# A change to a kernel

A Trainium2 kernel in raw Bass. Each change is traced through the code before it is run; then its result is given, and at the end why.

## The inputs

From the reference program:

~~~python
D_MODEL = 2048
BATCH = 1
SEQ = 256
DEPTH = 2
HEAD_DIM = 128
N_HEADS = D_MODEL // HEAD_DIM
H_DIFF = N_HEADS // 4
H_FOX = (N_HEADS - H_DIFF) // 2
H_DIL = N_HEADS - H_FOX - H_DIFF
DIFF_QK_DIM = HEAD_DIM // 2
DIFF_V_DIM = HEAD_DIM
DIL_PATTERNS = ((128, 1), (512, 4), (2048, 16))
Q_BLOCK = 128
NUM_BUCKETS = 32
MAX_DISTANCE = 2048
D_FF = 4 * D_MODEL
N_MOD = 6
RMS_EPS = 1e-6
FOX_QKV = 3 * H_FOX * HEAD_DIM
DIL_QKV = 3 * H_DIL * HEAD_DIM
DIFF_QK = 4 * H_DIFF * DIFF_QK_DIM
DIFF_V = H_DIFF * DIFF_V_DIM
P_IN = FOX_QKV + H_FOX + DIL_QKV + DIFF_QK + DIFF_V
SPLIT_IDX = [FOX_QKV, FOX_QKV + H_FOX, FOX_QKV + H_FOX + DIL_QKV, FOX_QKV + H_FOX + DIL_QKV + DIFF_QK]
kernel_name = "hybrid_fox_dilated_diff_adaln"
_drawn_inputs = setup_inputs
def setup_inputs(seed: int = 0) -> dict:
    key = jax.random.key(seed)
    ks = jax.random.split(key, 18)
    f32 = jnp.float32
    nrm = lambda k, shape, s: jax.random.normal(k, shape, f32) * s
    return {
        "x": nrm(ks[0], (BATCH, SEQ, D_MODEL), 1.0),
        "c": nrm(ks[1], (BATCH, D_MODEL), 1.0),
        "w_ada": nrm(ks[2], (DEPTH, D_MODEL, N_MOD * D_MODEL), 0.5 * D_MODEL ** -0.5),
        "b_ada": nrm(ks[3], (DEPTH, N_MOD * D_MODEL), 0.02),
        "norm1_g": 1.0 + nrm(ks[4], (DEPTH, D_MODEL), 0.05),
        "w_in": nrm(ks[5], (DEPTH, D_MODEL, P_IN), D_MODEL ** -0.5),
        "b_forget": 2.0 + nrm(ks[6], (DEPTH, H_FOX), 0.5),
        "lambda_q1": nrm(ks[7], (DEPTH, DIFF_QK_DIM), 0.1),
        "lambda_k1": nrm(ks[8], (DEPTH, DIFF_QK_DIM), 0.1),
        "lambda_q2": nrm(ks[9], (DEPTH, DIFF_QK_DIM), 0.1),
        "lambda_k2": nrm(ks[10], (DEPTH, DIFF_QK_DIM), 0.1),
        "diff_subln_g": 1.0 + nrm(ks[11], (DEPTH, DIFF_V_DIM), 0.05),
        "w_out": nrm(ks[12], (DEPTH, D_MODEL, D_MODEL), D_MODEL ** -0.5),
        "norm2_g": 1.0 + nrm(ks[13], (DEPTH, D_MODEL), 0.05),
        "w_mlp1": nrm(ks[14], (DEPTH, D_MODEL, D_FF), D_MODEL ** -0.5),
        "w_mlp2": nrm(ks[15], (DEPTH, D_FF, D_MODEL), D_FF ** -0.5),
        "rel_table": nrm(ks[16], (NUM_BUCKETS, H_DIL + H_DIFF), 0.5),
        "final_norm_g": 1.0 + nrm(ks[17], (D_MODEL,), 0.05),
    }
def setup_inputs(seed=0):
    import zlib
    import numpy as np
    out = dict(_drawn_inputs(seed))
    spreads = {}
    factors = {'lambda_q1': 3.587,
     'lambda_k1': 5.643,
     'lambda_q2': 8.0,
     'lambda_k2': 7.144,
     'diff_subln_g': 4.45}
    for name, (base, spread) in spreads.items():
        noise = np.random.default_rng([zlib.crc32(name.encode()), seed]).standard_normal(out[name].shape)
        drawn = base * np.exp(spread * noise) if base else spread * noise
        out[name] = __import__('jax').numpy.asarray(drawn.astype(out[name].dtype))
    for name, factor in factors.items():
        out[name] = (out[name] * factor).astype(out[name].dtype)
    return out
~~~

## The kernel

This version passes the check below. Parts that the changes do not touch are left out, as marked.

~~~python
from contextlib import ExitStack
import math
import numpy as np
import concourse.bass as bass
from concourse import mybir
F32 = mybir.dt.float32
F32R = mybir.dt.float32r
ALU = mybir.AluOpType
ACT = mybir.ActivationFunctionType
AX_X = mybir.AxisListType.X
P = 128
D = 2048
S = 256
DEPTH = 2
TB = S // P
KT = D // P
HD = 128
H_FOX, H_DIL, H_DIFF = 6, 6, 4
DQK = 64
D_FF = 4 * D
# ... lines 21 to 24 left out
NB = H_DIL + H_DIFF
# ... lines 26 to 28 left out
RING = 4
GROUPS = 48
FF0 = 16
PART = 1024
# ... lines 33 to 38 left out
NORM_BANKS = (4, 5, 2, 3, 6, 7, 4, 5)
B_T, B_Y, B_M = 4, 6, 7
TILES_0, TILES_1 = [1] * 8, [2] * 4 + [0] * 4
TILES_B = [[1] * 6 + [0] * 2, [1] * 6 + [0] * 2, [1] * 4 + [0] * 4]
TILES_11 = [1] * 6 + [0] * 2
TILES_OUT = [1] * 10 + [0] * 2 + [1] * 16 + [0] * 4
# ... lines 45 to 50 stand in the diff
             + [(j, k) for j in (2, 3) for k in range(CH)])
def lam_init(layer):
    return 0.8 - 0.6 * math.exp(-0.3 * layer)
def shape_constants():
    dist = np.arange(-(P - 1), 2 * P)
# ... lines 56 to 68 left out
    kinds = np.zeros((2, NB), np.float32)
# ... lines 70 to 77 left out
def trunk(nc, x, c, w_ada, b_ada, norm1_g, w_in, b_forget, lambda_q1, lambda_k1, lambda_q2, lambda_k2,
          diff_subln_g, w_out, norm2_g, w_mlp1, w_mlp2, rel_table, final_norm_g,
          hot, kinds, causal, tri, ident, flip, out):
    with ExitStack() as ctx:
# ... lines 82 to 84 left out
        def sem(name):
            return ctx.enter_context(nc.semaphore(name))
        x_res = sb("x_res", [P, TB, D])
# ... lines 88 to 90 left out
        ada_raw = sb("ada_raw", [P, 4, PART])
        ada_acc = sb("ada_acc", [P, 2, PART])
        w_raw = sb("w_raw", [P, RING, 2, N])
        w_hi, w_lo = sb("w_hi", [P, RING, 2, N], F32R), sb("w_lo", [P, RING, 2, N], F32R)
        area = sb("area", [P, 7168])
        bias = sb("bias", [P, NB, S])
        ident_sb, tri_sb = sb("ident_sb", [P, P]), sb("tri_sb", [P, P])
        causal_sb = sb("causal_sb", [P, S])
        ones, minus = sb("ones", [P, S]), sb("minus", [H_FOX, P])
        cols = sb("cols", [P, 80])
# ... lines 101 to 106 left out
        ssq, ssum, msq, rstd = sb("ssq", [P, TB, 2]), sb("ssum", [P, TB]), sb("msq", [P, TB]), sb("rstd", [P, TB])
# ... lines 108 to 112 left out
        ps = ctx.enter_context(nc.psum_tensor("ps", [P, 8, 512], F32))
        qkv = area[:, 0:3072].rearrange("p (g t n) -> p g t n", g=3, t=TB)
        q_t, k_t = area[:, 3072:3584], area[:, 3584:4096]
        z = area[:, 4096:5632].rearrange("p (m n) -> p m n", n=384)
        f_row = area[:, 5376:5632]
        f_one = area[:, 4864:5376].rearrange("p (a n) -> p a n", a=2)
        pair_bias = f_one
        p_t = area[:, 5632:6400].rearrange("p (a n) -> p a n", a=2)
        y32 = area[:, 6400:6912]
        fx, fa, fe, fl, fm, lf = (area[0:H_FOX, 3072 + S * n:3072 + S * (n + 1)] for n in range(6))
        u_tok = area[:, 4096:5120].rearrange("p (t n) -> p t n", t=TB)
        u32 = area[:, 5120:6144].rearrange("p (b n) -> p b n", b=2)
        gated = area[:, 0:1024].rearrange("p (t n) -> p t n", t=TB)
        squares = area[:, 1024:2560], area[:, 2560:3072]
        xn = area[:, 4096:6144].rearrange("p (b t n) -> p b t n", b=2, t=TB)
        h32 = area[:, 6144:7168].rearrange("p (b n) -> p b n", b=2)
        final_g = ada_acc[:, :, :].rearrange("p s n -> p (s n)")
        hot_sb = area[0:34, 0:383]
        by_dist = area[0:NB, 1792:2175]
        flip_sb = area[:, 640 + 16:640 + 16 + P]
        flipped = area[:, 4096 + 512:4096 + 512 + NB * S].rearrange("p (h j) -> p h j", h=NB)
        rows_sb = area[0:80, 512:640]
        table_sb = area[0:34, 640:650]
        lam_sb = area[:, 1024:1536].rearrange("p (a l d) -> p a l d", a=4, l=DEPTH)
        lam_junk = area[:, 1536:1792].rearrange("p (a d) -> p a d", a=4)
        w_landed = [sem(f"w_landed{s}") for s in range(RING)]
        w_rounded = sem("w_rounded")
        w_split = sem("w_split")
# ... lines 141 to 146 stand in the diff
        mod_out = sem("mod_out")
        out_act = sem("out_act")
        out_dve = sem("out_dve")
        gated_done = sem("gated_done")
        x_first = sem("x_first")
        sq_done = sem("sq_done")
        stat_sum, stat_ms, stat_rstd = sem("stat_sum"), sem("stat_ms"), sem("stat_rstd")
        gsc_done = sem("gsc_done")
        xn_done = sem("xn_done")
        xt_done = sem("xt_done")
        h_even, h_odd = sem("h_even"), sem("h_odd")
        h_rounded, h_split = sem("h_rounded"), sem("h_split")
        wf_landed, wf_rounded, wf_split = sem("wf_landed"), sem("wf_rounded"), sem("wf_split")
        f_logits, f_x, f_a, f_e, f_l, f_min, f_log = (sem(k) for k in (
            "f_logits", "f_x", "f_a", "f_e", "f_l", "f_min", "f_log"))
        f_turned, f_tok, f_sums, f_copied, f_masked = (sem(k) for k in (
            "f_turned", "f_tok", "f_sums", "f_copied", "f_masked"))
        qk_turned, qk_copied = sem("qk_turned"), sem("qk_copied")
        scored, z_done, exp_done, rden_done, rlam_done, first_scaled, p_done = (sem(k) for k in (
            "scored", "z_done", "exp_done", "rden_done", "rlam_done", "first_scaled", "p_done"))
        p_turned, p_copied, y_done, y_hi, y_lo = (sem(k) for k in ("p_turned", "p_copied", "y_done", "y_hi", "y_lo"))
        ysq_done, yms_done, yrs_done, yn_done, yn_turned, y32_done = (sem(k) for k in (
            "ysq_done", "yms_done", "yrs_done", "yn_done", "yn_turned", "y32_done"))
        relu_done, relu_turned, u32_done, u_rounded, u_split = (sem(k) for k in (
            "relu_done", "relu_turned", "u32_done", "u_rounded", "u_split"))
        s_const, s_rows, s_x, s_lam, s_small, s_fin = (sem(k) for k in (
            "s_const", "s_rows", "s_x", "s_lam", "s_small", "s_fin"))
        fill_done, rows_turned, cols_done = sem("fill_done"), sem("rows_turned"), sem("cols_done")
        bias_mm, dist_mm, dist_out, dist_saved, flipped_in, bias_out, lam_dot, lam_exp, lam_diff, lam_done = (sem(k) for k in (
            "bias_mm", "dist_mm", "dist_out", "dist_saved", "flipped_in", "bias_out", "lam_dot", "lam_exp", "lam_diff", "lam_done"))
        bias_taken, stood, stood_pool = sem("bias_taken"), sem("stood"), sem("stood_pool")
        y_final, s_out = sem("y_final"), sem("s_out")
        scratch = nc.dram_tensor("bias_by_distance", (NB, 383), F32).ap()
        blocks = bass.AP(tensor=scratch.tensor, offset=scratch.offset, ap=[[1, P], [383, NB], [1, S]])
        def tiles0(l):
            return START_TILES + l * (OWN_TILES + START_TILES)
        def chunk_no(l, g):
            return CH * (GROUPS * l + g)
        W_IN_GROUPS, GATED = 12, 20
        block = ctx.enter_context(nc.Block())
        @block.sync
        def _(sp):
            def load_chunk(q, s, sources):
                sp.wait_ge(w_split, q + 1)
# ... lines 191 to 197 stand in the diff
                for c in range(loaded, CH):
                    load_chunk(q + c, c % RING, sources(c))
                    counts, first, tile = before if c < 4 else tiles
                    at = c + 4 if c < 4 else c - 4
                    for n in range(first + sum(counts[:at]), first + sum(counts[:at + 1])):
# ... lines 203 to 210 left out
            def dil_kv(wi, i):
                return two(wi, COL_DIL + H_DIL * HD + S * i, COL_DIL + 2 * H_DIL * HD + S * i)
            none = ([0] * 8, 0, None)
            sp.dma_start(rows_sb[0:16, :], c.rearrange("b (k p) -> (b k) p", p=P)).then_inc(s_rows, 16)
            sp.dma_start(rows_sb[16:48, :], norm1_g.rearrange("l (k p) -> (l k) p", p=P)).then_inc(s_rows, 16)
# ... lines 216 to 222 stand in the diff
            sp.dma_start(flip_sb, flip).then_inc(s_const, 16)
            sp.dma_start(table_sb[0:NUM_BUCKETS, :], rel_table).then_inc(s_const, 16)
            sp.dma_start(table_sb[NUM_BUCKETS:NUM_BUCKETS + 2, :], kinds).then_inc(s_const, 16)
            for n, v in enumerate((lambda_q1, lambda_k1, lambda_q2, lambda_k2)):
                for l in range(DEPTH):
                    sp.dma_start(lam_sb[:, n, l, :], v[l:l + 1, :].to_broadcast([P, DQK])).then_inc(s_lam, 16)
            for l in range(DEPTH):
                sp.dma_start(sub_raw[:, l:l + 1], diff_subln_g[l].rearrange("(p a) -> p a", a=1)).then_inc(s_small, 16)
                sp.dma_start(bf[:, l:l + 1], b_forget[l].rearrange("(p a) -> p a", a=1)).then_inc(s_small, 16)
            for t in range(TB):
                sp.dma_start(x_res[:, t, :], x[0, t * P:(t + 1) * P, :]).then_inc(s_x, 16)
            for t in range(4, START_TILES):
# ... lines 235 to 241 stand in the diff
                if t == 16:
                    sp.wait_ge(dist_saved, 16)
                    sp.dma_start(flipped, blocks).then_inc(flipped_in, 16)
            for l in range(DEPTH):
                wi = w_in[l].rearrange("(k p) n -> p k n", p=P)
                wo = w_out[l].rearrange("(k p) n -> p k n", p=P)
# ... lines 248 to 253 stand in the diff
                def triple(i, qk, qv):
                    tile = lambda n: load_tile(l, t0 + 16 + 16 * i + n, n, 3 * D + PART * i)
                    q = chunk_no(l, 2) + 3 * CH * i
                    group(q, dil_kv(wi, i), none, (TILES_B[0], 0, tile))
                    group(q + CH, qk, (TILES_B[0], 0, tile), (TILES_B[1], 6, tile))
                    group(q + 2 * CH, qv, (TILES_B[1], 6, tile), (TILES_B[2], 12, tile))
                with sp.Fori(0, 2) as i:
                    triple(i, fox_qk(wi, i + 1), fox_v_dil_q(wi, i + 1))
                triple(2, two(wi, COL_DIFF, COL_DIFF + 512), two(wi, COL_DIFF + S, COL_DIFF + 1024))
                def tile_c(n):
                    load_tile(l, t0 + 64 + n, n % 16, (2 * D if n < 16 else 4 * D) + PART)
                group(chunk_no(l, 11), two(wi, COL_DIFF + 512 + S, COL_DIFF + 1024 + S), none, (TILES_11, 0, tile_c))
                tiles_c = TILES_11 + TILES_OUT
                for s, (j, k) in enumerate(OUT_ORDER):
                    load_chunk(chunk_no(l, 12) + s, s % RING, [(0, N, wo[:, 2 * k:2 * k + 2, N * j:N * j + N])])
                    for n in range(sum(tiles_c[:s + 4]), sum(tiles_c[:s + 5])):
                        tile_c(n)
                def quarter(f, before, counts, tile):
                    for j in range(8):
                        if j < 4:
                            src = lambda c: [(0, N, w1[:, 2 * c:2 * c + 2, bass.ds(D * f + N * j, N)])]
                        else:
                            src = lambda c: [(0, N, w2[:, bass.ds(KT * f + 2 * c, 2), N * (j - 4):N * (j - 3)])]
                        group(chunk_no(l, FF0) + 8 * CH * f + CH * j, src,
                              (counts[j - 1], sum(map(sum, counts[:j - 1])), tile) if j else before,
# ... lines 279 to 285 left out
            sp.wait_ge(mod_summed, PARTS)
            sp.dma_start(final_g, final_norm_g.rearrange("(a n) -> a n", a=1).to_broadcast([P, D])).then_inc(s_fin, 16)
            for n in range(4 * TB):
                t, j = n % TB, n // TB
                sp.wait_ge(y_final, n + 1)
                sp.dma_start(out[0, t * P:(t + 1) * P, N * j:N * j + N], x_res[:, t, N * j:N * j + N]).then_inc(s_out, 16)
            sp.wait_ge(s_out, 16 * 4 * TB)
        @block.gpsimd
        def _(pool):
            pool.sem_inc(w_split, RING)
            pool.sem_inc(w_used, RING)
            pool.sem_inc(a_done, 4)
            pool.sem_inc(u_split, 2)
            pool.sem_inc(y_lo, 1)
# ... lines 300 to 303 left out
            def start_part(n, slot, free, layer, col):
                if free is not None:
                    pool.wait_ge(mod_summed, free)
                    pool.sem_inc(stood_pool, 1)
                pool.memset(ada_acc[:, slot, :], 0.0).then_inc(acc_zeroed, 1)
                pool.wait_ge(acc_zeroed, n + 1)
                pool.dma_start(ada_acc[0:1, slot, :], b_ada[layer:layer + 1, bass.ds(col, PART)]).then_inc(acc_bias[slot], 16)
# ... lines 311 to 341 left out
        def _(act):
            def round_chunk(q, s, turn):
                act.wait_ge(w_landed[s], 32 * turn)
                act.wait_ge(w_used, q + 1)
                act.activation(w_hi[:, s], w_raw[:, s], ACT.Copy).then_inc(w_rounded, 1)
# ... lines 347 to 356 left out
            def mod_column(n, dst):
                act.wait_ge(mod_summed, n + 1)
                act.activation(dst, ps[:, B_M, 0:8], ACT.Copy).then_inc(mod_out, 1)
            def mod_row(n, col):
                act.wait_ge(mod_summed, n + 1)
                act.activation(gate[:, bass.ds(col, N)], ps[:, B_Y, :], ACT.Copy)
                act.activation(gate[:, bass.ds(col + N, N)], ps[:, B_M, :], ACT.Copy).then_inc(mod_out, 1)
            def qkv_out(l, g, slot, bank):
                act.wait_ge(w_used, RING + CH * GROUPS * l + CH * g + CH)
                act.activation(qkv[:, slot, 0, :], ps[:, bank, :], ACT.Copy)
                act.activation(qkv[:, slot, 1, :], ps[:, bank + 1, :], ACT.Copy).then_inc(out_act, 1)
            def qk_copy(pair, scale):
                act.wait_ge(qk_turned, pair + 1)
                act.activation(q_t, ps[:, B_T, :], ACT.Copy, scale=scale)
                act.activation(k_t, ps[:, B_T + 1, :], ACT.Copy).then_inc(qk_copied, 1)
            def exps(pair, maps):
                act.wait_ge(z_done, pair + 1)
                for m in range(maps):
                    for b in range(TB):
                        r = z[:, m, P * b:P + 2 * P * b]
                        last = act.activation(r, r, ACT.Exp, scale=-1.0, bias=low[:, 2 * m + b:2 * m + b + 1],
                                              accum_out=den[:, 2 * m + b:2 * m + b + 1])
                last.then_inc(exp_done, 1)
            def p_copy(pair):
                act.wait_ge(p_turned, pair + 1)
                act.activation(p_t[:, 0, :], ps[:, B_T, 0:384], ACT.Copy)
                act.activation(p_t[:, 1, :], ps[:, B_T + 1, 0:384], ACT.Copy).then_inc(p_copied, 1)
# ... lines 384 to 387 left out
            def y_squares(pair):
                act.wait_ge(y_done, pair + 1)
                for m in range(4):
                    last = act.activation(y32[:, m * P:(m + 1) * P], ps[:, B_Y, m * P:(m + 1) * P], ACT.Square,
                                          accum_out=yss[:, m:m + 1])
                last.then_inc(ysq_done, 1)
            def y_gain(l, n, k):
                act.wait_ge(yn_turned, n + 1)
                act.activation(y32, ps[:, B_M, :], ACT.Copy, scale=sub_col[:, l:l + 1]).then_inc(y32_done, 1)
                act.wait_ge(y32_done, n + 1)
                act.activation(u_hi[:, k:k + 2, :], y32.rearrange("p (a n) -> p a n", a=2), ACT.Copy).then_inc(y_hi, 1)
            def squares_ahead(n, groups):
                act.wait_ge(out_dve, groups)
                for t in range(TB):
                    if t:
                        act.wait_ge(sq_done, 4 * n + 1)
                    act.activation(squares[0], x_res[:, t, 0:3 * N], ACT.Square, accum_out=ssq[:, t, 0:1]).then_inc(sq_done, 1)
            def squares_rest(n, firsts, groups):
                for t in range(TB):
# ... lines 407 to 410 left out
                    act.wait_ge(sq_done, 4 * n + 2 + t)
                    act.activation(squares[1], x_res[:, t, 3 * N:D], ACT.Square, accum_out=ssq[:, t, 1:2]).then_inc(sq_done, 1)
            def build_h(n):
                act.wait_ge(gsc_done, n + 1)
                for u in range(8):
                    if u % 2 == 0:
# ... lines 417 to 419 left out
                        for a in range(2):
                            k = 2 * u + a
                            last = act.activation(h32[:, 0, a * S:(a + 1) * S], ps[:, NORM_BANKS[u], a * S:(a + 1) * S],
                                                  ACT.Identity, scale=gsc[:, k:k + 1], bias=mods[:, n % 2, 0, k:k + 1])
# ... lines 424 to 427 left out
                    act.activation(h_hi[:, 2 * u:2 * u + 2, :], h32[:, u % 2, :].rearrange("p (a n) -> p a n", a=2),
                                   ACT.Copy).then_inc(h_rounded, 1)
            act.wait_ge(rows_turned, 1)
            act.activation(cols[:], ps[:, B_T, 0:80], ACT.Copy).then_inc(cols_done, 1)
            act.wait_ge(lam_dot, 1)
            act.activation(lam_e[:], lam_s[:], ACT.Exp).then_inc(lam_exp, 1)
            act.wait_ge(dist_mm, 1)
            act.activation(by_dist, ps[0:NB, 0, 0:383], ACT.Copy).then_inc(dist_out, 1)
            for h in range(0, NB, 2):
                act.wait_ge(bias_mm, h // 2 + 1)
                act.activation(bias[:, h:h + 2, :], ps[:, h // 2 % 4, :].rearrange("p (a n) -> p a n", a=2), ACT.Copy)\
                   .then_inc(bias_out, 1)
            act.wait_ge(s_x, 32)
            act.wait_ge(fill_done, 1)
            for t in range(TB):
                act.activation(area[:, D * (t + 1):D * (t + 2)], x_res[:, t, :], ACT.Square, accum_out=ssq[:, t, 0:1])\
                   .then_inc(sq_done, 2)
            for n in range(4):
                if n == 3:
                    for s in range(RING):
                        round_chunk(s, s, 1)
                mod_column(n, mods[:, 0, n // 2, 8 * (n % 2):8 * (n % 2) + 8])
            for l in range(DEPTH):
                n0, pair0, last_layer = tiles0(l) // 16, PAIRS * l, l == DEPTH - 1
                if l:
                    squares_ahead(2 * l, GATED * l - 1)
                    squares_rest(2 * l, GATED * l, GATED * l)
                build_h(2 * l)
                def round_forget():
                    act.wait_ge(wf_landed, 16 * (l + 1))
                    act.activation(wf_hi[:], wf_raw[:], ACT.Copy).then_inc(wf_rounded, 1)
                def log_forget():
# ... lines 460 to 464 left out
                    act.activation(fl, fe, ACT.Ln, bias=1.0).then_inc(f_l, 1)
                group(l, 0, {0: round_forget, 7: log_forget}, lambda: qkv_out(l, 0, 0, PAIR_A))
                def forget_tokens():
                    act.wait_ge(f_turned, l + 1)
                    act.activation(lf_tok[:].rearrange("p t h -> p (t h)"), ps[:, B_M, 0:TB * H_FOX], ACT.Copy).then_inc(f_tok, 1)
                def forget_copy():
                    act.wait_ge(f_sums, l + 1)
                    act.activation(f_row[0:H_FOX, :], ps[0:H_FOX, B_M, 0:S], ACT.Copy).then_inc(f_copied, 1)
# ... lines 473 to 498 left out
                def quarter(first, i):
                    f = i + (4 * l + first)
                    for j in range(8):
                        def squared():
                            for b in range(2):
# ... lines 504 to 506 left out
                                act.activation(u32[:, b, :], ps[:, B_T + b, :], ACT.Square).then_inc(u32_done, 1)
                                act.wait_ge(u32_done, u + 1)
                                k = 4 * (j - 1) + 2 * b
                                act.activation(u_hi[:, k:k + 2, :], u32[:, b, :].rearrange("p (a n) -> p a n", a=2),
                                               ACT.Copy).then_inc(u_rounded, 1)
                        def relu():
                            act.wait_ge(w_used, 8 * CH * i + (RING + chunk_no(l, FF0) + 8 * CH * first + CH * (j + 1)))
# ... lines 514 to 517 left out
                        if j in (3, 6) and first == 0:
                            side[1 if j == 6 else 2] = lambda: mod_row(n0 + 5 + j // 3, PART * (j // 6))
# ... lines 520 to 523 left out
                        group(l, 8 * i + (FF0 + 8 * first + j), side, relu if j < 4 else lambda: None,
                              last=last_layer and first == 2 and j == 7 and isinstance(i, int) and i == 1)
# ... lines 526 to 532 left out
                        quarter(2, i)
            squares_ahead(2 * DEPTH, GATED * DEPTH - 1)
            squares_rest(2 * DEPTH, GATED * DEPTH, GATED * DEPTH)
        @block.vector
        def _(dve):
# ... lines 538 to 548 stand in the diff
                for n in range(4 if last else CH):
                    if n == 7:
                        take_out()
                    split_chunk(CH * GROUPS * l + CH * g + (n + 4), n % RING)
                    for m in range(sum(counts[:n]), sum(counts[:n + 1])):
# ... lines 554 to 558 left out
            def logits(pair, kind, heads, maps):
                dve.wait_ge(scored, pair + 1)
                dve.sem_inc(stood, 1)
                for m in range(maps):
                    head = m % 2
                    for b in range(TB):
                        cols_ = slice(P * b, P + 2 * P * b)
                        add = (causal_sb[:, (1 - b) * P:S] if kind == "fox" else
                               pair_bias[:, head, (1 - b) * P:S] if kind == "dil" else bias[:, heads + head, (1 - b) * P:S])
# ... lines 568 to 580 left out
            def diff_weights(l, pair, n):
# ... lines 582 to 592 left out
                for m in range(2):
                    for b in range(TB):
                        at = slice(P * b, P + 2 * P * b)
                        last = dve.scalar_tensor_tensor(out=z[:, m, at], in0=z[:, 2 + m, at],
# ... lines 597 to 615 left out
            def add_gated(d, used, bank, col):
                dve.wait_ge(w_used, RING + used)
# ... lines 618 to 626 left out
            def norm_stats(n):
                dve.wait_ge(sq_done, 4 * n + 4)
                dve.tensor_tensor(ssum[:], ssq[:, :, 0], ssq[:, :, 1], ALU.add).then_inc(stat_sum, 1)
                dve.wait_ge(stat_sum, n + 1)
                dve.tensor_scalar(msq[:], ssum[:], 1.0 / D, EPS, ALU.mult, ALU.add).then_inc(stat_ms, 1)
# ... lines 632 to 640 left out
            def gain_scale(n, parts):
                dve.wait_ge(mod_out, parts)
# ... lines 643 to 661 left out
            def norm(n, parts):
                gain_scale(n, parts)
# ... lines 664 to 677 left out
            dve.wait_ge(s_small, 16 * 2 * DEPTH)
            for l in range(DEPTH):
                dve.tensor_scalar(neglam[:, l:l + 1], lam_d[:, l:l + 1], -lam_init(l), None, ALU.add)
                dve.tensor_scalar(sub_col[:, l:l + 1], sub_raw[:, l:l + 1], 1.0 - lam_init(l), None, ALU.mult)\
                   .then_inc(lam_done, 1)
# ... lines 683 to 696 stand in the diff
                nothing = lambda: None
                if l:
                    norm(2 * l, n0)
                else:
                    gain_scale(0, n0)
# ... lines 702 to 708 left out
                def forget_logits():
                    dve.wait_ge(f_logits, l + 1)
                    dve.tensor_scalar(fx, ps[0:H_FOX, B_M, 0:S], bf[:, l:l + 1], None, ALU.add).then_inc(f_x, 1)
# ... lines 712 to 717 left out
                tile_a = lambda m: sum_tile(t0, m, 0, in0 + 1)
                group(l, 0, TILES_0, tile_a, {0: split_forget, 7: lambda: (forget_logits(), forget_logs())}, nothing)
                group(l, 1, TILES_1, lambda m: tile_a(8 + m), {}, nothing)
                with dve.Fori(0, 3) as i:
                    def tile_b(first):
                        return lambda m: sum_tile(16 * i + (t0 + 16), first + m, 1, i + (in1 + 1))
# ... lines 724 to 729 left out
                    def take_bias():
                        dve.tensor_copy(pair_bias, bias[:, bass.ds(2 * i, 2), :]).then_inc(bias_taken, 1)
# ... lines 732 to 755 left out
                for s in range(32):
                    if s == 14:
                        dve.wait_ge(mod_out, n0 + 1)
# ... lines 759 to 761 left out
                    if s == 24:
                        dve.wait_ge(mod_out, n0 + 5)
# ... lines 764 to 772 left out
                def quarter(f0, i):
                    f = i + (4 * l + f0)
                    for j in range(8):
# ... lines 776 to 781 left out
                        def add_up():
                            if j in (4, 6) and f0 == 0:
                                dve.wait_ge(mod_out, n0 + 5 + j // 2)
# ... lines 785 to 791 left out
                        elif f0 == 2 and not last_layer:
                            counts = TILES_NEXT
                            slot, k0 = j // 4, 4 * (j % 4)
# ... lines 795 to 812 left out
            for n in range(4 * TB):
                t, j = n % TB, n // TB
                dve.scalar_tensor_tensor(out=x_res[:, t, N * j:N * j + N], in0=x_res[:, t, N * j:N * j + N],
# ... lines 816 to 818 left out
        def _(pe):
            def multiply(q, s, k, hi, lo, bank, first, last):
                pe.wait_ge(w_split, RING + q + 1)
                for a in range(2):
                    for t in range(TB):
# ... lines 824 to 827 left out
                        mm = pe.matmul(o, x_hi, w_lo[:, s, a, :], start=False, stop=last and a == 1)
                mm.then_inc(w_used, 1)
            def group(q, hi, lo, bank, side={}, ahead={}):
                for c in range(CH):
                    if c in ahead:
                        ahead[c]()
                    multiply(q + c, c % RING, c, hi, lo, bank, c == 0, c == CH - 1)
# ... lines 835 to 848 stand in the diff
            def turn_piece(n, s, parts):
                pe.wait_ge(xn_done, 4 * n + s + 1)
                if s == 2:
                    pe.wait_ge(mod_out, parts)
                if s == 3:
                    pe.wait_ge(h_even, 4 * n + 1)
                    pe.wait_ge(h_odd, 4 * n + 1)
                for u in range(2):
                    for a in range(2):
                        for t in range(TB):
                            col = (2 * u + a) * P
                            mm = pe.transpose(ps[:, NORM_BANKS[2 * s + u], a * S + t * P:a * S + (t + 1) * P],
                                              xn[:, s % 2, t, col:col + P], ident_sb[:])
                    mm.then_inc(xt_done, 1)
            def need_h(n):
                return {c: (lambda c=c: pe.wait_ge(h_split, 8 * n + c + 1)) for c in range(CH)}
            def turn_qk(pair, outs, q, k):
                pe.wait_ge(out_act, outs)
                for b, (slot, col) in enumerate((q, k)):
                    for a in range(2):
                        for t in range(TB):
                            mm = pe.transpose(ps[:, B_T + b, a * S + t * P:a * S + (t + 1) * P],
                                              qkv[:, slot, t, col + a * HD:col + (a + 1) * HD], ident_sb[:])
                mm.then_inc(qk_turned, 1)
            def score(pair, kind, parts, fox_pairs=None):
                pe.wait_ge(qk_copied, pair + 1)
                pe.wait_ge(y_lo, pair + 1)
                pe.wait_ge(mod_out, parts)
                if kind == "fox":
                    pe.wait_ge(f_masked, fox_pairs)
                for a in range(2):
                    for b in range(TB):
                        keys = P * (b + 1)
                        o = ps[:, B_Y + a, P * b:P * b + keys]
                        mm = pe.matmul(o, q_t[:, a * S + b * P:a * S + (b + 1) * P], k_t[:, a * S:a * S + keys],
                                       start=True, stop=kind != "fox")
                        if kind == "fox":
                            pe.matmul(o, f_one[0:H_FOX, a, b * P:(b + 1) * P], ones[0:H_FOX, 0:keys], start=False, stop=False)
                            mm = pe.matmul(o, minus[:, :], f_one[0:H_FOX, a, 0:keys], start=False, stop=True)
                mm.then_inc(scored, 1)
            def score_diff(pair, parts):
                pe.wait_ge(qk_copied, pair + 1)
                pe.wait_ge(y_lo, pair + 1)
                pe.wait_ge(mod_out, parts)
                for a in range(2):
                    for m in range(2):
                        r = slice(DQK * m, DQK * (m + 1))
                        for b in range(TB):
                            keys = P * (b + 1)
                            mm = pe.matmul(ps[:, B_T + 2 * a + m, P * b:P * b + keys],
                                           q_t[r, a * S + b * P:a * S + (b + 1) * P], k_t[r, a * S:a * S + keys],
                                           start=True, stop=True)
                mm.then_inc(scored, 1)
            def turn_p(pair):
                pe.wait_ge(p_done, pair + 1)
                for a in range(2):
                    for n in range(3):
                        mm = pe.transpose(ps[:, B_T + a, n * P:(n + 1) * P], z[:, a, n * P:(n + 1) * P], ident_sb[:])
                mm.then_inc(p_turned, 1)
            def mix(pair, slot, col):
                pe.wait_ge(p_copied, pair + 1)
                for a in range(2):
                    v = [qkv[:, slot, t, col + a * HD:col + (a + 1) * HD] for t in range(TB)]
                    pe.matmul(ps[:, B_Y, a * S:(a + 1) * S], v[0], p_t[:, a, 0:S], start=True, stop=False)
                    mm = pe.matmul(ps[:, B_Y, a * S + P:(a + 1) * S], v[1], p_t[:, a, S:384], start=False, stop=True)
                mm.then_inc(y_done, 1)
            def mix_diff(pair, slot, col):
                pe.wait_ge(p_copied, pair + 1)
                for a in range(2):
                    v = [qkv[:, slot, t, col + a * HD:col + (a + 1) * HD] for t in range(TB)]
# ... lines 919 to 921 left out
                    mm = pe.matmul(o[1], p_t[:, a, 2 * P:3 * P], v[1], start=False, stop=True)
                mm.then_inc(y_done, 1)
            def turn_y(n):
                pe.wait_ge(yn_done, n + 1)
                for m in range(4):
                    mm = pe.transpose(ps[:, B_M, m * P:(m + 1) * P], y32[:, m * P:(m + 1) * P], ident_sb[:])
                mm.then_inc(yn_turned, 1)
            pe.wait_ge(s_rows, 64)
            pe.transpose(ps[:, B_T, 0:80], rows_sb, ident_sb[0:80, 0:80]).then_inc(rows_turned, 1)
            pe.wait_ge(s_const, 96)
            pe.matmul(ps[0:NB, 0, 0:383], table_sb, hot_sb, start=True, stop=True).then_inc(dist_mm, 1)
            pe.wait_ge(flipped_in, 16)
            for h in range(0, NB, 2):
                if h // 2 >= 4:
                    pe.wait_ge(bias_out, h // 2 - 3)
                pe.matmul(ps[:, h // 2 % 4, :], flip_sb, flipped[:, h:h + 2, :], start=True, stop=True).then_inc(bias_mm, 1)
            pe.wait_ge(fill_done, 1)
            for n in range(4):
                if n == 3:
# ... lines 941 to 947 stand in the diff
                for s in range(0 if l else 2, 4):
                    turn_piece(2 * l, s, n0)
                group(chunk_no(l, 0), h_hi, h_lo, PAIR_A, ahead=need_h(2 * l))
                pe.wait_ge(wf_split, l + 1)
                pe.wait_ge(mod_out, n0)
                o = ps[0:H_FOX, B_M, 0:S]
                for k in range(KT):
                    pe.matmul(o, wf_hi[:, k, :], h_hi[:, k, :], start=k == 0, stop=False)
                    pe.matmul(o, wf_hi[:, k, :], h_lo[:, k, :], start=False, stop=False)
                    mm = pe.matmul(o, wf_lo[:, k, :], h_hi[:, k, :], start=False, stop=k == KT - 1)
                mm.then_inc(f_logits, 1)
                def turn_forget():
                    pe.wait_ge(f_log, l + 1)
                    for t in range(TB):
                        mm = pe.transpose(ps[:, B_M, t * H_FOX:(t + 1) * H_FOX], lf[:, t * P:(t + 1) * P],
                                          ident_sb[0:H_FOX, 0:H_FOX])
                    mm.then_inc(f_turned, 1)
                def cumulate():
                    pe.wait_ge(f_tok, l + 1)
                    o = ps[0:H_FOX, B_M, :]
                    pe.matmul(o[:, 0:P], lf_tok[:, 0, :], tri_sb[:], start=True, stop=True)
                    pe.matmul(o[:, P:S], lf_tok[:, 0, :], ones[:, 0:P], start=True, stop=False)
# ... lines 970 to 974 left out
                with pe.Fori(0, 3) as i:
                    q, pf, pd = 3 * CH * i + chunk_no(l, 2), 2 * i + pair0, 2 * i + (pair0 + 1)
                    parts = i + (n0 + 1)
# ... lines 978 to 1014 left out
                def quarter(first, i):
                    f = i + (4 * l + first)
                    before = 4 * i + (GATED * l + 4 + 4 * first)
                    for j in range(8):
                        def turn_hidden():
# ... lines 1020 to 1023 left out
                            for b in range(2):
                                for a in range(2):
                                    for t in range(TB):
                                        col = (2 * b + a) * P
                                        mm = pe.transpose(ps[:, B_T + b, a * S + t * P:a * S + (t + 1) * P],
                                                          u_tok[:, t, col:col + P], ident_sb[:])
                                mm.then_inc(relu_turned, 1)
                        ahead, side = need_h(2 * l + 1) if j == 0 and first == 0 else {}, {}
                        if j in (0, 1):
                            pe.wait_ge(out_dve, before + j - 1)
                        if j in (6, 7):
                            pe.wait_ge(out_dve, before + j - 5)
# ... lines 1036 to 1064 left out
~~~

## The check

Each version is built for the chip and then run in the instruction-level simulator with its race detector on. The run must end, and the outputs must be finite and agree with the reference within bounds. A version can fail by a data race, a semaphore race, a deadlock, NaN or inf, wrong values, a read of memory that it has not written, or a refusal by the build. The simulator fills memory that was never written with NaN and refuses most reads of bytes that still belong to an earlier tile.

## Change 1, to the kernel above

~~~diff
--- before.py
+++ after.py
@@ -45,6 +45,7 @@
 TILES_GATE2 = [[1] * 6 + [0] * 2, [1] * 5 + [0] * 3, [1] * 5 + [0] * 3] * 2 + [[0] * 8] * 2
 TILES_NEXT = [1] * 4 + [0] * 4
 START_TILES = 64
+DIRECT = START_TILES // 4
 OWN_TILES = 128
 PARTS = (START_TILES + OWN_TILES) // 16 * DEPTH
 OUT_ORDER = ([(j, k) for j in (0, 1) for k in range(6)] + [(j, k) for j in (0, 1) for k in (6, 7)]
@@ -141,6 +142,7 @@
         w_used = sem("w_used")
         a_landed = [sem(f"a_landed{s}") for s in range(4)]
         a_done = sem("a_done")
+        a_direct = sem("a_direct")
         acc_zeroed = sem("acc_zeroed")
         acc_bias = [sem(f"acc_bias{s}") for s in range(2)]
         mod_summed = sem("mod_summed")
@@ -191,7 +193,8 @@
                 for lo, width, src in sources:
                     sp.dma_start(w_raw[:, s, :, lo:lo + width], src).then_inc(w_landed[s], 32 // len(sources))
             def load_tile(layer, t, k, col):
-                sp.wait_ge(a_done, t + 1)
+                if t is not None:
+                    sp.wait_ge(a_done, t - DIRECT + 1)
                 sp.dma_start(ada_raw[:, k % 4, :], w_ada[layer, k * P:(k + 1) * P, bass.ds(col, PART)])\
                   .then_inc(a_landed[k % 4], 16)
             def group(q, sources, before, tiles, loaded=0):
@@ -216,7 +219,7 @@
             sp.dma_start(rows_sb[48:80, :], norm2_g.rearrange("l (k p) -> (l k) p", p=P)).then_inc(s_rows, 16)
             sp.dma_start(ident_sb[:], ident).then_inc(s_rows, 16)
             for t in range(4):
-                load_tile(0, t, t, 0)
+                load_tile(0, None, t, 0)
             sp.dma_start(tri_sb[:], tri).then_inc(s_const, 16)
             sp.dma_start(causal_sb[:], causal).then_inc(s_const, 16)
             sp.dma_start(hot_sb, hot).then_inc(s_const, 16)
@@ -235,7 +238,11 @@
                 if t == 48:
                     for s in range(RING):
                         load_chunk(s, s, fox_qk(w_in[0].rearrange("(k p) n -> p k n", p=P), 0)(s))
-                load_tile(0, t, t % 16, t // 16 * PART)
+                if t % 4 == 3:
+                    sp.wait_ge(a_direct, t // 4)
+                else:
+                    sp.wait_ge(a_done, 4 + 3 * (t // 4 - 1) + t % 4 + 1)
+                load_tile(0, None, t % 16, t // 16 * PART)
                 if t == 8:
                     sp.wait_ge(dist_out, 1)
                     sp.dma_start(scratch, by_dist).then_inc(dist_saved, 16)
@@ -248,6 +255,8 @@
                 w1 = w_mlp1[l].rearrange("(k p) n -> p k n", p=P)
                 w2 = w_mlp2[l].rearrange("(k p) n -> p k n", p=P)
                 t0 = tiles0(l)
+                if l == 0:
+                    sp.wait_ge(a_direct, DIRECT)
                 tile_a = lambda n: load_tile(l, t0 + n, n, 2 * D)
                 group(chunk_no(l, 0), fox_qk(wi, 0), none, (TILES_0, 0, tile_a), loaded=0 if l else RING)
                 group(chunk_no(l, 1), fox_v_dil_q(wi, 0), (TILES_0, 0, tile_a), (TILES_1, 8, tile_a))
@@ -538,11 +547,11 @@
             def split_chunk(q, s):
                 dve.wait_ge(w_rounded, q + 1)
                 dve.tensor_tensor(w_lo[:, s], w_raw[:, s], w_hi[:, s].bitcast(F32), ALU.subtract).then_inc(w_split, 1)
-            def sum_tile(t, k, slot, parts):
+            def sum_tile(t, k, slot, parts, before=None):
                 dve.wait_ge(a_landed[k % 4], 4 * t + 16 * (k // 4 + 1))
                 if k == 0:
                     dve.wait_ge(acc_bias[slot], 16 * parts)
-                dve.wait_ge(a_done, t + k + 4)
+                dve.wait_ge(a_done, 4 + (t + k - DIRECT if before is None else before))
                 dve.scalar_tensor_tensor(out=ada_acc[:, slot, :], in0=ada_raw[:, k % 4, :], scalar=cols[:, k:k + 1],
                                          in1=ada_acc[:, slot, :], op0=ALU.mult, op1=ALU.add).then_inc(a_done, 1)
             def group(l, g, counts, tile, side, take_out, last=False):
@@ -683,14 +692,15 @@
             dve.wait_ge(cols_done, 1)
             for t in range(START_TILES):
                 n = t // 16
-                sum_tile(16 * n, t % 16, n % 2, n // 2 + 1)
+                if t % 4 < 3:
+                    sum_tile(16 * n, t % 16, n % 2, n // 2 + 1, 3 * (t // 4) + t % 4)
                 if t == 24:
                     norm_stats(0)
                 if t == 32:
                     scale_piece(0, 0)
                     scale_piece(0, 1)
-                if t in range(54, 54 + RING):
-                    split_chunk(t - 54, t - 54)
+                if t >= START_TILES - 2 * RING and t % 2:
+                    split_chunk((t - 56) // 2, (t - 56) // 2)
             for l in range(DEPTH):
                 t0, n0, pair0, last_layer = tiles0(l), tiles0(l) // 16, PAIRS * l, l == DEPTH - 1
                 in0, in1 = 2 + 5 * l, 2 + 7 * l
@@ -835,14 +845,29 @@
                     if c in side:
                         side[c]()
             def sum_columns(n, slot):
-                pe.wait_ge(a_done, 16 * n + 20)
-                if not (isinstance(n, int) and n == 0):
-                    pe.wait_ge(mod_out, n)
+                pe.wait_ge(a_done, 16 * n + (20 - DIRECT))
+                pe.wait_ge(mod_out, n)
                 for m in range(8):
                     mm = pe.matmul(ps[:, B_M, m:m + 1], ada_acc[:, slot, m * P:(m + 1) * P], ones[:, 0:1], start=True, stop=True)
                 mm.then_inc(mod_summed, 1)
+            def start_columns(n, slot):
+                if n:
+                    pe.wait_ge(mod_out, n)
+                for k in (3, 7, 11, None, 15):
+                    if k is None:
+                        pe.wait_ge(a_done, 12 * n + 16)
+                    else:
+                        pe.wait_ge(a_landed[3], 16 * (4 * n + k // 4 + 1))
+                    for m in range(8):
+                        tile, by = ((ada_acc[:, slot, m * P:(m + 1) * P], ones[:, 0:1]) if k is None else
+                                    (ada_raw[:, 3, m * P:(m + 1) * P], cols[:, k:k + 1]))
+                        mm = pe.matmul(ps[:, B_M, m:m + 1], tile, by, start=k == 3 and m == 0, stop=k == 15)
+                    if k is not None:
+                        mm.then_inc(a_direct, 1)
+                pe.wait_ge(a_direct, 4 * n + 4)
+                pe.sem_inc(mod_summed, 1)
             def sum_rows(n, slot):
-                pe.wait_ge(a_done, 16 * n + 20)
+                pe.wait_ge(a_done, 16 * n + (20 - DIRECT))
                 pe.wait_ge(mod_out, n)
                 pe.matmul(ps[:, B_Y, :], ones[:, 0:P], ada_acc[:, slot, 0:N], start=True, stop=True)
                 pe.matmul(ps[:, B_M, :], ones[:, 0:P], ada_acc[:, slot, N:2 * N], start=True, stop=True).then_inc(mod_summed, 1)
@@ -941,7 +966,7 @@
                     turn_piece(0, 0, 0)
                     pe.wait_ge(bias_out, NB // 2)
                     turn_piece(0, 1, 0)
-                sum_columns(n, n % 2)
+                start_columns(n, n % 2)
             for l in range(DEPTH):
                 n0, pair0 = tiles0(l) // 16, PAIRS * l
                 outs = W_IN_GROUPS * l
~~~

### Trace

1. The diff, in order.
   - Constant `DIRECT = 16`.
   - New semaphore `a_direct`.
   - `load_tile`: the wait becomes `a_done >= t - DIRECT + 1`, and there is none when `t` is None.
   - First four tile loads pass None.
   - SP start loop, t = 4..63: `t % 4 == 3` waits on `a_direct >= t // 4`, others on a recounted `a_done`; ring slots of `ada_raw` are unchanged.
   - SP, l == 0: waits `a_direct >= 16` before layer loads.
   - DVE `sum_tile`: recounted `a_done` wait, argument `before`.
   - DVE start loop: skips tiles with t % 4 == 3; `split_chunk` moves to odd t from 57.
   - PE: `sum_columns` and `sum_rows` waits are lowered by 16; new `start_columns` writes `ps[:, B_M, 0:8]` (bank 7) from `ada_raw[:, 3]` and `ada_acc`.
   - PE start loop calls `start_columns`.

2. DVE counts. Pool gives `a_done` 4. DVE adds one for each of t = 0, 1, 2, 4, 5, 6, ..., 62, 48 in all, ending at 52. The `before` value is 3*(t//4) + t%4: t=0 waits 4, t=4 waits 7, t=30 waits 4+23=27, t=62 waits 4+47=51. Each equals the previous DVE sum's count, so the accumulation into `ada_acc` is ordered. At t=64 (t0=64, k=0) the wait is 4+64-16=52, which agrees.

3. SP slot reuse in the start loop. t=4 waits 5, so tile 0 is summed. t=8 waits 4+3+0+1=8, so tile 4 (index 3) is summed. t=61 waits 4+42+1+1=48, so tile 57 (index 43) is summed. For slot 3, t=7 waits `a_direct` 1, meaning tile 3 is multiplied; t=63 waits 15, meaning tile 59. The reuse is protected.

4. Does the layer's first `load_tile` overrun slot 0? At t=64 it waits `a_done >= 49`, while tile 60 (index 45) finishes at 50, so that wait alone is too weak. The line `sp.wait_ge(a_direct, DIRECT)` precedes it. The 16th `a_direct` increment comes from n=3, k=15, behind `pe.wait_ge(a_done, 12 * n + 16)` = 52. All 48 sums are then complete. At t=68 the wait is 53, which is tile 64 done. The weak count is covered.

5. `start_columns` as an accumulation. Only k=3, m=0 has `start`. By the Trainium skill's PSUM page, that clears the written bits of the whole bank on the quadrants written; all 128 partitions are written here. By these bits alone, columns 1..7 then overwrite at k=3 and add for k=7, 11, None and 15. The sum is 12 tiles through `ada_acc` times ones, plus four tiles times `cols[:, k]`, with bias included in `ada_acc`. `cols` is fp32 in SBUF; the operands are fp32 on both sides, 128 stationary columns by one moving column. The arithmetic holds.

6. Does PE read `cols` or `ada_raw` too early? `a_landed[3]` at 16*(4n + k//4 + 1) is 16 for tile 3 and 256 for tile 63. For `cols`, written by ACT with `cols_done`, `start_columns` has no direct wait. Before it, PE waits `flipped_in`, and that DMA follows `dist_out`, issued by ACT after the `cols` copy; the last `bias_out` relation is similar. ACT completes `by_dist` after `cols` in its queue, and `dist_saved` waits on it. No uncovered first read is established here.

7. The last item uses `flipped_in`, so the order of the PE start must be checked against SP. PE issues, in this order:
   - `pe.wait_ge(s_rows, 64)`, the transpose;
   - `pe.wait_ge(s_const, 96)`, the `dist_mm` matmul;
   - `pe.wait_ge(flipped_in, 16)`;
   - the bias matmuls, `fill_done`;
   - `for n in range(4)` with `start_columns(n, n % 2)`.
   
   The first `a_direct` increment can therefore occur only after `flipped_in` reaches 16.

8. Who raises `flipped_in`? Only SP, with `sp.dma_start(flipped, blocks).then_inc(flipped_in, 16)` under `if t == 16`. SP by hand:
   - t=4 waits `a_done` 5, which DVE reaches after tile 0;
   - t=5 waits 6 and t=6 waits 7, both reachable;
   - t=7 has t % 4 == 3, so SP waits `a_direct >= 1`.
   
   SP stops there, before t=8 with the `scratch` store and before t=16 with the `flipped` load. Is there any other source for `a_direct`? It is a new name, the diff adds no pool increment for it, and its only increment stands in `start_columns`. The unshown pool lines are unchanged by the diff and so cannot name it.

9. Following the cycle. PE holds at `flipped_in >= 16`, which needs SP at t=16. SP holds at `a_direct >= 1`, which needs PE past `flipped_in`. DVE sums tiles 4, 5 and 6 and then wants tile 8, never loaded. ACT writes `by_dist` and waits on `bias_mm`. Before the change SP's tile loads waited only on `a_done`, which DVE raised without PE's bias work, so t=16 was reachable. The skill's hang page names an unsatisfiable set of semaphore waits as a cause of kernel hangs. This one does not depend on timing.

10. Remaining places. `split_chunk` at t = 57, 59, 61, 63 takes chunks 0..3; ACT rounds them after `mod_column(2)`, which needs 36 sums, ending at tile 46, so no further cycle arises. `pe.sem_inc(mod_summed, 1)` follows a wait on the completed `a_direct` 4n+4, so it does not fire ahead of the matmuls. `sum_rows` at n=4 waits 64+4=68, which is 52+16 and correct.

11. Weighing. The counts and slot reuse hold in the steady state. The startup order closes a two-engine cycle, SP at t=7 against PE at `flipped_in`, on every schedule, before any later access. The forecast is that the run stops with instructions waiting on each other.

Verdict before the run: it deadlocks (chance of passing: 3 in 100).

### Result

The version deadlocked.

~~~text
DeadlockException: Deadlock detected!
simulate(): machine quiescent with 30 timeline(s) still parked — deadlock:
  core 0 I-10717: parked on SemWait { wait: SyncWait { sync_type: semaphore, id: 186, ant_name: Some("flipped_in"), wait_mode: sem_ge_imm, wait_value: Some(16), wait_reg: None }, receive_overhead_ns: 29 }
  core 0 I-3826: parked on SemWait { wait: SyncWait { sync_type: semaphore, id: 116, ant_name: Some("mod_summed"), wait_mode: sem_ge_imm, wait_value: Some(1), wait_reg: None }, receive_overhead_ns: 8 }
  core 0 I-3996: parked on SemWait { wait: SyncWait { sync_type: semaphore, id: 182, ant_name: Some("bias_mm"), wait_mode: sem_ge_imm, wait_value: Some(1), wait_reg: None }, receive_overhead_ns: 8 }
[cut]
~~~

## Why change 1 failed

Another version passed the same check. Against the failing version (the hunks that bear on the fault; 2 others are left out):

~~~diff
--- before.py
+++ after.py
@@ -131,6 +131,7 @@
         hot_sb = area[0:34, 0:383]
         by_dist = area[0:NB, 1792:2175]
         flip_sb = area[:, 640 + 16:640 + 16 + P]
+        squares_start = area[:, 2176:2176 + D]
         flipped = area[:, 4096 + 512:4096 + 512 + NB * S].rearrange("p (h j) -> p h j", h=NB)
         rows_sb = area[0:80, 512:640]
         table_sb = area[0:34, 640:650]
@@ -442,16 +443,18 @@
             act.activation(lam_e[:], lam_s[:], ACT.Exp).then_inc(lam_exp, 1)
             act.wait_ge(dist_mm, 1)
             act.activation(by_dist, ps[0:NB, 0, 0:383], ACT.Copy).then_inc(dist_out, 1)
-            for h in range(0, NB, 2):
-                act.wait_ge(bias_mm, h // 2 + 1)
-                act.activation(bias[:, h:h + 2, :], ps[:, h // 2 % 4, :].rearrange("p (a n) -> p a n", a=2), ACT.Copy)\
-                   .then_inc(bias_out, 1)
             act.wait_ge(s_x, 32)
             act.wait_ge(fill_done, 1)
             for t in range(TB):
-                act.activation(area[:, D * (t + 1):D * (t + 2)], x_res[:, t, :], ACT.Square, accum_out=ssq[:, t, 0:1])\
-                   .then_inc(sq_done, 2)
+                if t:
+                    act.wait_ge(sq_done, 2)
+                act.activation(squares_start, x_res[:, t, :], ACT.Square, accum_out=ssq[:, t, 0:1]).then_inc(sq_done, 2)
             for n in range(4):
+                if n == 1:
+                    for h in range(0, NB, 2):
+                        act.wait_ge(bias_mm, h // 2 + 1)
+                        act.activation(bias[:, h:h + 2, :], ps[:, h // 2 % 4, :].rearrange("p (a n) -> p a n", a=2), ACT.Copy)\
+                           .then_inc(bias_out, 1)
                 if n == 3:
                     for s in range(RING):
                         round_chunk(s, s, 1)
@@ -955,13 +959,15 @@
             pe.transpose(ps[:, B_T, 0:80], rows_sb, ident_sb[0:80, 0:80]).then_inc(rows_turned, 1)
             pe.wait_ge(s_const, 96)
             pe.matmul(ps[0:NB, 0, 0:383], table_sb, hot_sb, start=True, stop=True).then_inc(dist_mm, 1)
-            pe.wait_ge(flipped_in, 16)
-            for h in range(0, NB, 2):
-                if h // 2 >= 4:
-                    pe.wait_ge(bias_out, h // 2 - 3)
-                pe.matmul(ps[:, h // 2 % 4, :], flip_sb, flipped[:, h:h + 2, :], start=True, stop=True).then_inc(bias_mm, 1)
             pe.wait_ge(fill_done, 1)
+            pe.wait_ge(cols_done, 1)
             for n in range(4):
+                if n == 1:
+                    pe.wait_ge(flipped_in, 16)
+                    for h in range(0, NB, 2):
+                        if h // 2 >= 4:
+                            pe.wait_ge(bias_out, h // 2 - 3)
+                        pe.matmul(ps[:, h // 2 % 4, :], flip_sb, flipped[:, h:h + 2, :], start=True, stop=True).then_inc(bias_mm, 1)
                 if n == 3:
                     turn_piece(0, 0, 0)
                     pe.wait_ge(bias_out, NB // 2)
~~~

SP and PE wait on each other. At t = 7, SP runs `sp.wait_ge(a_direct, t // 4)` and needs 1. Only `start_columns` increments `a_direct`, and PE calls it after `pe.wait_ge(flipped_in, 16)`. The only DMA that raises `flipped_in` is issued by SP under `if t == 16`. PE is thus parked at `flipped_in`, as I-10717 shows, and ACT at `bias_mm` 1. The park on `mod_summed` 1 is likely Pool's `pool.wait_ge(mod_summed, free)`. SP's own park is not in the visible text.

The earlier kernel paced SP by `a_done`, which DVE raised without PE's bias work.

The repair moves PE's bias block to n = 1. `start_columns(0)` then supplies `a_direct` 1, 2 and 3 for t = 7, 11 and 15, SP reaches t = 16, and the cycle is cured. ACT's bias copies move along, so its squares now run before them. `squares_start` ends at 4224, below `flipped` at 4608, while the old range 2048 to 6144 would overlap it. `pe.wait_ge(cols_done, 1)` replaces the order that the bias block had given.

The deciding rule comes from the code: an increment behind a wait cannot feed the work that satisfies that wait. A chip would hang too; the Trainium skill's "Debugging Trainium Hangs" lists unsatisfiable semaphore waits as a cause.

The trace in hindsight. The forecast was right and so was its cause. Step 8 decided it, with step 7's PE order: SP stops at t = 7 and the `flipped` load stands at t = 16. Step 9's states agree with the parks on `flipped_in` and `bias_mm`. The recounted numbers hold: 48 sums ending at 52, `a_done` 49 against 50 for tile 60, and 36 sums through tile 46.

Step 6 has one false phrase, "`dist_saved` waits on it". SP waits on `dist_out`; `dist_saved` is raised by the `scratch` store issued after that wait. The order it argues for still holds in this version, because PE passes `flipped_in` before reading `cols`.

The result does not settle the accumulation in step 5 or the values it would give: `start_columns` is never reached in this run.

To carry over. When a change paces a DMA-issuing queue by a new semaphore from another engine, list every wait ahead of that semaphore's first increment and check that none needs a DMA the same queue issues later.
